# A change to a kernel

A Trainium2 kernel in raw Bass. Each change is traced through the code before it is run; then its result is given, and at the end why.

## The inputs

From the reference program:

~~~python
D_MODEL = 1024
BATCH = 1
SEQ = 1024
DEPTH = 2
CHUNK = 64
Q_BLOCK = 128
RMS_EPS = 1e-6
N_BUCKETS = 32
MAX_DISTANCE = 128
A_HEADS = 4
A_HEAD_DIM = 64
A_V_DIM = 2 * A_HEAD_DIM
A_WIDTH = A_HEADS * A_V_DIM
B_HEADS = 8
B_HEAD_DIM = 64
B_WIDTH = B_HEADS * B_HEAD_DIM
IDX_HEADS = 8
IDX_DIM = 64
TOPK_MAX = 256
BIAS_HEADS = A_HEADS + B_HEADS
L0_WIDTH = A_WIDTH + B_WIDTH
L0_SIZES = (A_HEADS * 2 * A_HEAD_DIM, A_HEADS * 2 * A_HEAD_DIM, A_WIDTH,
            B_WIDTH, B_HEAD_DIM, B_HEAD_DIM,
            IDX_HEADS * IDX_DIM, IDX_DIM, IDX_HEADS,
            L0_WIDTH)
L0_COLS = sum(L0_SIZES)
C_HEADS = 16
C_NOPE = 64
C_ROPE = 32
C_V = 64
Q_LORA = 384
KV_LORA = 256
C_WIDTH = C_HEADS * C_V
ROPE_THETA = 10000.0
L1_SIZES = (Q_LORA, KV_LORA, C_ROPE, C_WIDTH)
L1_COLS = sum(L1_SIZES)
N_EVEN = (DEPTH + 1) // 2
N_ODD = DEPTH // 2
DEPTH_2 = 1
HEAD_DIM = 64
MIX_WIDTH = D_MODEL
ATTN_WIDTH = MIX_WIDTH // 2
FOURIER_WIDTH = MIX_WIDTH - ATTN_WIDTH
Q_PER_KV = 4
def setup_inputs(seed=0):
    out = dict(first_inputs(seed))
    for name, value in second_inputs(seed + 1).items():
        if name != "x":
            out[name + "_2"] = value
    return out
def setup_inputs(seed=0):
    import zlib
    import numpy as np
    out = dict(_drawn_inputs(seed))
    spreads = {}
    factors = {'e_norm': 3.543,
     'e_lam_k1': 5.14,
     'e_lam_q2': 5.408,
     'e_subln': 7.591,
     'o_norm': 8.0,
     'o_q_norm': 8.0,
     'o_kv_norm': 8.0,
     'final_norm': 2.769,
     'rel_bias_2': 4.604,
     'b_ada_2': 3.554,
     'norm_mix_g_2': 8.0,
     'norm_ffn_g_2': 8.0,
     'b_fourier_2': 8.0,
     'q_norm_g_2': 8.0,
     'k_norm_g_2': 8.0,
     'sink_2': 8.0}
    for name, (base, spread) in spreads.items():
        noise = np.random.default_rng([zlib.crc32(name.encode()), seed]).standard_normal(out[name].shape)
        drawn = base * np.exp(spread * noise) if base else spread * noise
        out[name] = __import__('jax').numpy.asarray(drawn.astype(out[name].dtype))
    for name, factor in factors.items():
        out[name] = (out[name] * factor).astype(out[name].dtype)
    return out
~~~

## The kernel

This version passes the check below. Parts that the changes do not touch are left out, as marked.

~~~python
import math
from contextlib import ExitStack
import numpy as np
import concourse.bass as bass
from concourse import mybir
F32 = mybir.dt.float32
F32R = mybir.dt.float32r
I32 = mybir.dt.int32
U32 = mybir.dt.uint32
BF16 = mybir.dt.bfloat16
ALU = mybir.AluOpType
ACT = mybir.ActivationFunctionType
AX = mybir.AxisListType
P = 128
SEQ = 1024
D = 1024
NB = SEQ // P
KD = D // P
EPS = 1e-6
NEG = -1.0e30
TAKEN = -3.0e38
CHUNK = 64
TOPK = 256
A_HEADS, A_DIM, A_V = 4, 64, 128
B_HEADS, B_DIM = 8, 64
LAM_INIT = 0.8 - 0.6 * math.exp(-0.3 * 0)
C_HEADS, C_NOPE, C_ROPE, C_V = 16, 64, 32, 64
C_DIM = C_NOPE + C_ROPE
Q_LORA, KV_LORA = 384, 256
W_HEADS, W_KV, W_DIM = 8, 2, 64
EXPERTS, CAP, FF = 16, 128, 1024
REL_LEN, REL_ZERO = 512, 255
class Core:
    def __init__(self, nc, ctx):
        self.nc, self.ctx = nc, ctx
        self.scope = ctx
        self.taken = []
    def sb(self, name, shape, dtype=F32):
        return self.scope.enter_context(self.nc.sbuf_tensor(name, shape, dtype))
    def sem(self, name):
        self.taken.append(self.nc.alloc_semaphore(name=name))
        return self.taken[-1]
    def lasting_sems(self, name, n):
        return [self.nc.alloc_semaphore(name=f"{name}{i}") for i in range(n)]
    def clear_semaphores(self):
        self.nc.clear_and_free_semaphores(self.taken)
        self.nc.all_engine_barrier()
        self.taken = []
    def sems(self, name, n):
        return [self.sem(f"{name}{i}") for i in range(n)]
    def dram(self, name, shape):
        return self.nc.dram_tensor(name, shape, F32).ap()
class Chain:
    def __init__(self, core, name):
        self.sem, self.n, self.eng = core.sem(name), 0, None
    def note(self, ins):
        self.n += 1
        ins.then_inc(self.sem, 1)
    def wait(self):
        self.eng.wait_ge(self.sem, self.n)
    def __call__(self, ins):
        self.note(ins)
        self.wait()
def rows(ap):
    return ap.rearrange("(k p) n -> p k n", p=P)
class Tables:
    def __init__(self, k, a, t, onehot, band, lamv, lamp):
        self.nc, self.a, self.t, self.onehot, self.band, self.lamv, self.lamp = k.nc, a, t, onehot, band, lamv, lamp
        self.tab1 = k.sb("tab1", [32, 12])
# ... lines 70 to 81 stand in the diff
        e.dma_start(self.band, a["c_band"]).then_inc(in_, 16)
    def load_lambda(self, e):
        for i, n in enumerate(("e_lam_q1", "e_lam_k1", "e_lam_q2", "e_lam_k2")):
# ... lines 85 to 91 stand in the diff
        nc, link, ps, rows_ = self.nc, self.link, self.t.ps, self.t.bias_rows
        link.eng = e
        e.wait_ge(self.pe_, 2)
        link(nc.vector.tensor_copy(self.far[:], ps[0:12, 4, 0:1]))
        nc.vector.tensor_scalar(rows_[0:12, :], ps[0:12, 4, :], self.far[:], 8.0, ALU.subtract, ALU.mult).then_inc(self.ready, 1)
        nc.vector.scalar_tensor_tensor(rows_[32:40, :], ps[0:8, 5, :], 8.0, self.band, ALU.mult, ALU.add).then_inc(self.ready, 1)
    def dve_dots(self, e):
        nc, link = self.nc, self.link
        e.wait_ge(self.lam_in, 64)
        for i in range(2):
            ins = nc.vector.tensor_tensor_reduce(out=self.lamp, in0=self.lamv[:, 2 * i, :], in1=self.lamv[:, 2 * i + 1, :],
                                                 scale=1.0, scalar=0.0, op0=ALU.mult, op1=ALU.add,
                                                 accum_out=self.lamd[:, i:i + 1])
            link(ins) if i == 0 else ins.then_inc(self.dot, 1)
    def act(self, e):
        e.wait_ge(self.dot, 1)
        self.nc.scalar.activation(self.lamd[:, 2:4], self.lamd[:, 0:2], ACT.Exp).then_inc(self.ex, 1)
    def dve_lambda(self, e):
        nc, link, neg = self.nc, self.link, self.t.neglam
        e.wait_ge(self.ex, 1)
        link(nc.vector.tensor_tensor(neg[:], self.lamd[:, 3:4], self.lamd[:, 2:3], ALU.subtract))
        link(nc.vector.tensor_scalar(neg[:], neg[:], -LAM_INIT, None, ALU.add))
class Norm:
    BUFS = 3
    def __init__(self, k, tag, t, src, gain, hT, ndim=D, keep=None, banks=range(4), xbuf=None, junk=None):
        self.nc, self.t, self.src, self.gain, self.hT, self.ndim = k.nc, t, src, gain, hT, ndim
        self.keep, self.banks = keep, banks
        self.kc = ndim // P
        per = min(4, self.kc)
        self.parts = [(c, min(per, self.kc - c)) for c in range(0, self.kc, per)]
        self.NG = len(self.parts)
        if keep is None:
            self.xbuf = xbuf or [k.sb(f"{tag}_x{i}", [P, ndim]) for i in range(self.BUFS)]
            self.x_in = k.sems(f"{tag}_xin", self.BUFS)
        self.junk = k.sb(f"{tag}_junk", [P, ndim])[:] if junk is None else junk
        self.gcol = k.sb(f"{tag}_g", [P, self.kc])
        self.eps = k.sb(f"{tag}_eps", [P, 1])
        self.warm = k.sb(f"{tag}_warm", [P, 1])
        self.stat = k.sb(f"{tag}_stat", [P, 3, NB])
        self.g_in, self.eps_set = k.sem(f"{tag}_gin"), k.sem(f"{tag}_eps")
        self.squares = k.sem(f"{tag}_sq")
        self.root = k.sem(f"{tag}_root")
        self.scaled = k.sem(f"{tag}_scaled")
        self.turned, self.moved = k.sem(f"{tag}_turned"), k.sem(f"{tag}_moved")
        self.link = Chain(k, f"{tag}_chain")
    def X(self, b):
        return self.keep[:, b, :] if self.keep is not None else self.xbuf[b % self.BUFS][:]
    def load_gains(self, e):
        e.dma_start(self.gcol[:], self.gain).then_inc(self.g_in, 16)
    def load(self, e, b):
        last = b - self.BUFS
        if last >= 0:
            e.wait_ge(self.turned, (last + 1) * self.NG)
        e.dma_start(self.X(b), self.src[b * P:(b + 1) * P, :]).then_inc(self.x_in[b % self.BUFS], 16)
    def act(self, e, b):
        if b:
            e.wait_ge(self.squares, b)
        else:
            e.wait_ge(self.eps_set, 1)
            self.nc.scalar.activation(self.warm[:], self.eps[:], ACT.Sqrt)
        if self.keep is None:
            e.wait_ge(self.x_in[b % self.BUFS], 16 * (b // self.BUFS + 1))
        col = slice(b, b + 1)
        self.nc.scalar.activation(self.junk, self.X(b), ACT.Square, accum_out=self.stat[:, 0, col]).then_inc(self.squares, 1)
        e.wait_ge(self.squares, b + 1)
        self.nc.scalar.activation(self.stat[:, 1, col], self.stat[:, 0, col], ACT.Sqrt, bias=self.eps[:],
                                  scale=1.0 / self.ndim).then_inc(self.root, 1)
    def dve(self, e):
        for _ in self.dve_steps(e):
            pass
    def dve_steps(self, e):
        nc, link, stat = self.nc, self.link, self.stat
        link.eng = e
        nc.vector.memset(self.eps[:], EPS).then_inc(self.eps_set, 1)
        e.wait_ge(self.g_in, 16)
        for b in range(NB):
            e.wait_ge(self.root, b + 1)
# ... lines 169 to 181 left out
    def pe(self, e, b):
        e.wait_ge(self.scaled, b + 1)
        for i, (c, n) in enumerate(self.parts):
            g, nb = b * self.NG + i, len(self.banks)
            if g >= nb:
                e.wait_ge(self.moved, g - nb + 1)
            for j in range(n):
                last = self.nc.tensor.transpose(self.t.ps[:, self.banks[g % nb], j * P:(j + 1) * P],
                                                self.X(b)[:, (c + j) * P:(c + j + 1) * P], self.t.ident[:])
            last.then_inc(self.turned, 1)
class SummedNorm:
# ... lines 193 to 254 left out
        self.nc.scalar.activation(self.X(b), self.X(b), ACT.Copy, scale=self.stat[:, 1, b:b + 1]).then_inc(self.scaled, 1)
    def pe(self, e, b):
        e.wait_ge(self.scaled, b + 1)
        for i in range(self.NG):
            g = b * self.NG + i
            if g >= self.BANKS:
                e.wait_ge(self.moved, g - self.BANKS + 1)
            for j in range(4):
                c = 4 * i + j
                last = self.nc.tensor.transpose(self.t.ps[:, g % self.BANKS, j * P:(j + 1) * P], self.X(b)[:, c * P:(c + 1) * P],
                                                self.t.ident[:])
            last.then_inc(self.turned, 1)
# ... lines 267 to 284 left out
        high, low = (x[:, :, b * P:(b + 1) * P] for x in self.split)
# ... lines 286 to 326 left out
        self.kind, self.n, self.loads, self.put, self.slot, self.tile, self.of = kind, n, loads, put, slot, tile, of
# ... lines 328 to 333 left out
class Projection:
    def __init__(self, k, tag, t, hT, kc, strips, wbuf, banks, norm=None, sequence=None):
# ... lines 336 to 340 left out
        self.sequence = sequence or [(i, j) for i, s in enumerate(strips) for j in range(s.groups)]
        self.turn = {item: g for g, item in enumerate(self.sequence)}
# ... lines 343 to 356 left out
    def sp(self, e, after=(), before=None):
# ... lines 358 to 369 left out
    def order(self):
        done = 0 if self.norm else NB
        for i, j in self.sequence:
# ... lines 373 to 379 left out
    def pe(self, e):
        for item in self.order():
            if len(item) == 1:
                self.norm.pe(e, item[0])
            else:
                self.pe_group(e, *item)
    def pe_group(self, e, i, j):
# ... lines 387 to 389 left out
        if s.kind == "X":
            e.wait_ge(self.put, max(self.turn[s.of, j], g - len(self.banks)) + 1)
            for q in range(4):
                b = 4 * j + q
                last = nc.tensor.transpose(self.t.ps[:, bank, q * s.n:(q + 1) * s.n], s.tile[0:s.n, b * P:(b + 1) * P],
                                           self.t.ident[0:s.n, 0:s.n])
# ... lines 396 to 435 left out
class SplitProjection(Projection):
    def __init__(self, k, tag, t, strips, wide, raw, banks, norm, high_at, sequence=None, first=None):
        self.first = first
        high = [k.sb(f"{tag}_wh{i}", [P, KD, n], F32R) for i, n in enumerate(wide)]
        Projection.__init__(self, k, tag, t, None, KD, strips, high, banks, norm, sequence)
# ... lines 441 to 497 left out
    def dve_rows(self, e):
        norm = self.norm
        norm.dve_roots(e)
        norm.dve_scale_first(e)
        if self.first is not None:
            self.dve_low_half(e, 0, 0)
        for b in range(NB):
            norm.dve_move(e, b)
            if b < 2 and self.first is None:
                self.dve_low_half(e, 0, b)
            norm.dve_low(e, b)
            if b in (5, 6):
                self.dve_low_half(e, 1, b - 5)
# ... lines 511 to 599 left out
        self.out, self.after = out, after
# ... lines 601 to 606 left out
        self.n, self.bank, self.engine, self.moved, self.slot, self.used = n, 4 + n % 2, engine, moved, slot, used
class PairAttention:
# ... lines 609 to 616 left out
        sb, sem = k.sb, k.sem
# ... lines 618 to 704 left out
    def pe_turn(self, e, u, g):
        nc, pair = self.k.nc, self.pairs[u]
        c, n = pair.groups[g]
        for side in pair.sides:
# ... lines 709 to 714 left out
            for j in range(n):
                last = nc.tensor.transpose(self.t.ps[:, x.bank, j * P:(j + 1) * P],
                                           self.p[2 * (u % 2) + side][:, (c + j) * P:(c + j + 1) * P], self.t.ident[:])
            last.then_inc(self.turned, 1)
    def pe_sum(self, e, u):
# ... lines 720 to 724 left out
        if not pair.joined:
            e.wait_ge(self.inverse, self.inverse_by[u])
            nc.tensor.transpose(self.t.ps[:, 6, P:2 * P], self.over[u % 2][:], self.t.ident[:])
# ... lines 728 to 765 left out
    def pe(self, e):
        for far, nxt, cur in self.steps():
            groups = len(self.pairs[cur].groups) if cur is not None else 0
            first = [(far, 0)] if far is not None else []
            second = [(nxt, 1)] if nxt is not None else []
            if self.tiled and far in (0, 1):
                first, second = ([(0, 0), (0, 1)], []) if far == 0 else ([(1, 0)], [])
            if self.heads:
                self.pe_scores(e, *second, *first)
            if groups:
                self.pe_turn(e, cur, 0)
            if not self.heads:
                self.pe_scores(e, *(second + first if self.tiled else second))
            if groups > 1:
                self.pe_turn(e, cur, 1)
            if cur is not None:
                self.pe_turn_mix(e, cur)
                if self.rows:
                    self.rows.pe(e, self, cur)
                self.pe_pieces(e, self.pieces(cur))
            if not self.tiled:
                self.pe_scores(e, *first)
            if cur is not None:
                self.pe_sum(e, cur)
        if self.rows:
            self.rows.pe_end(e, self)
        else:
            self.pe_pieces(e, self.last_pieces())
    def pe_turn_mix(self, e, u):
# ... lines 795 to 800 left out
        for c in range(self.heads):
            last = self.k.nc.tensor.transpose(self.t.ps[:, x.bank, c * P:(c + 1) * P], self.mix[n % 2][:, c * P:(c + 1) * P],
                                              self.t.ident[:])
# ... lines 804 to 850 left out
    def act(self, e):
        self.k.nc.scalar.activation(self.warm[:], self.t.ident[:, 0:1], ACT.Exp)
# ... lines 853 to 872 left out
        if self.sums:
            for i in range(1 if self.sums.gain is None else 2):
                self.sums.act(e, self, NB - 2, i)
            self.k.nc.scalar.activation(self.warm[:], self.t.ident[:, 0:1], ACT.Sqrt)
# ... lines 877 to 885 left out
        S, top, far = self.S(u, side), st[:, 0, s], None
# ... lines 887 to 1020 left out
        self.high = k.sb("w_woh", [P, KD // 2, D], F32R)
# ... lines 1022 to 1033 left out
    def pe(self, e, n, h, c):
        first = c < self.FIRST
        if h == 0 and c == 0:
            e.wait_ge(self.fixed_lows, n + 1)
        if h == 0 and c == self.FIRST:
            if n == 0:
                e.wait_ge(self.lows, KD // 2)
            e.wait_ge(self.mix_lows, n + 1)
        i, cols = c % self.FIRST, slice(h * 512, (h + 1) * 512)
        xh, xl, wh, wl = (self.fixed_h, self.fixed_l, self.first_high, self.first_low) if first else (self.mix_h, self.mix_l, self.high, self.low)
        for part, (x, w) in enumerate(((xh, wh), (xh, wl), (xl, wh))):
            last = self.nc.tensor.matmul(self.t.ps[:, 7, :], x[:, i, :], w[:, i, cols], start=c == part == 0, stop=c == KD - 1 and part == 2)
        if h == 1 and c == self.FIRST - 1:
            last.then_inc(self.fixed_used, 1)
        return last
# ... lines 1049 to 1077 left out
class RowLogits:
# ... lines 1079 to 1101 left out
    def dve_start(self, e):
# ... lines 1103 to 1107 left out
        self.link(V.tensor_tensor(self.pick[:], t.ident[:, 0:EXPERTS], t.ident[:, 32:32 + EXPERTS], ALU.add))
        for i in (64, 96):
            self.link(V.tensor_tensor(self.pick[:], self.pick[:], t.ident[:, i:i + EXPERTS], ALU.add))
# ... lines 1111 to 1117 left out
    def turn(self, bank, y, i):
        for c in range(4 * i, 4 * i + 4):
            last = self.nc.tensor.transpose(self.t.ps[:, bank, (c % 4) * P:(c % 4 + 1) * P], y[:, c * P:(c + 1) * P], self.t.ident[:])
# ... lines 1121 to 1128 left out
    def pe(self, e, at, u):
        b = u // at.per - 2
        if b >= 0 and u % at.per == self.TURN:
            e.wait_ge(at.y_done, b + 1)
            for i in range(2):
                x = at.turns[u, "row", i]
                old = at.in_order[x.n - 2]
                e.wait_ge(at.moved[old.engine], old.moved)
                self.turn(x.bank, self.y[b], i).then_inc(at.turned, 1)
        elif b >= 0 and u % at.per == self.TURN + 1:
            x = at.turns[u, "part"]
            old = at.in_order[x.n - 2]
            e.wait_ge(at.moved[old.engine], old.moved)
            e.wait_ge(at.moved["act"], at.turns[u - 1, "row", 1].moved)
            for i in range(2):
                for g in range(4):
                    c = 4 * i + g
                    last = self.nc.tensor.matmul(self.t.ps[32 * g:32 * g + 32, x.bank, 0:P], self.wg[:, c, :], self.rT[b % 2][:, c, :],
                                                 start=i == 0, stop=i == 1)
            last.then_inc(at.turned, 1)
# ... lines 1149 to 1198 left out
    def act_end(self, e, at):
# ... lines 1200 to 1204 left out
        self.nc.scalar.activation(self.warm[:], self.t.ident[:, 0:1], ACT.Sqrt)
# ... lines 1206 to 1295 left out
class SplitNorm:
# ... lines 1297 to 1304 left out
        self.scaled, self.turned = k.sem("n0_scaled"), k.sem("n0_turned")
# ... lines 1306 to 1335 left out
    def pe(self, e, b):
        e.wait_ge(self.scaled, b + 1)
        for i in range(self.NG):
            g = b * self.NG + i
            if g >= 4:
                e.wait_ge(self.done, g - 3)
            for j in range(4):
                last = self.nc.tensor.transpose(self.t.ps[:, g % 4, j * P:(j + 1) * P], self.X(b)[:, (4 * i + j) * P:(4 * i + j + 1) * P],
                                                self.t.ident[:])
            last.then_inc(self.turned, 1)
    def parts(self, b, i):
        g = b * self.NG + i
        of = self.t.ps[:, g % 4, :].rearrange("p (c n) -> p c n", n=P)
# ... lines 1349 to 1359 left out
class SplitStrips:
    BANKS = range(4, 8)
    def __init__(self, k, t, norm, strips, slots, raw, own, sequence):
        self.k, self.t, self.norm, self.strips, self.slots, self.raw = k, t, norm, strips, slots, raw
        self.turn = {item: g for g, item in enumerate(sequence)}
# ... lines 1365 to 1373 left out
    def load_own(self, e, i):
        e.dma_start(self.own[i], rows(self.strips[i].loads[0][1])).then_inc(self.own_in, 16)
    def load(self, e, i):
        s, of = self.strips[i], rows(self.strips[i].loads[0][1])
# ... lines 1378 to 1402 left out
    def pe_group(self, e, i, j):
        nc, s, g = self.k.nc, self.strips[i], self.turn[i, j]
        bank = self.BANKS[g % 4]
        if s.kind == "X":
            e.wait_ge(self.put, max(self.turn[s.of, j], g - 4) + 1)
            for q in range(4):
                b = 4 * j + q
                last = nc.tensor.transpose(self.t.ps[:, bank, q * s.n:(q + 1) * s.n], s.tile[0:s.n, b * P:(b + 1) * P],
                                           self.t.ident[0:s.n, 0:s.n])
# ... lines 1412 to 1435 left out
class GateStrips:
    def __init__(self, k, tile, gateT_d):
        self.nc, self.tile, self.gateT_d = k.nc, tile, gateT_d
        self.ready, self.stored = k.sem("l0_gready"), k.lasting_sems("l0_gst", 2)
    def put(self, strip, start=None):
        def put(e, at, ps):
            n = 4 * strip + 2 * at[0] + at[1]
            if n == 0:
                start(e)
            if n >= 2:
                e.wait_ge(self.stored[n % 2], 16 * (n // 2))
            self.nc.scalar.activation(self.tile[n % 2], ps, ACT.Silu).then_inc(self.ready, 1)
            e.wait_ge(self.ready, n + 1)
            return self.nc.scalar.nop()
        return put
    def store(self, e, strip):
        for n in range(4 * strip, 4 * strip + 4):
            c, half = 2 * strip + n % 2, n % 4 // 2
            e.wait_ge(self.ready, n + 1)
            e.dma_start(self.gateT_d[4 * half:4 * half + 4, :, c, :].rearrange("j p n -> p j n"),
                        self.tile[n % 2].rearrange("p (j n) -> p j n", n=P)).then_inc(self.stored[n % 2], 16)
    def wait_stored(self, e):
        for i in range(2):
            e.wait_ge(self.stored[i], 16 * NB)
def layer0_project(k, a, t, early, qaT, kaT, va, qbT, kb, vw, sel, bias):
    nc = k.nc
    qiT, ki, relu = early.qiT, early.ki, early.relu
    W = a["e_w_in"][0]
    col = lambda c, n: [(0, W[:, c:c + n])]
    tables = Tables(k, a, t, sel[0:32, 0:REL_LEN], sel[0:8, REL_LEN:2 * REL_LEN], sel[:, 1024:1280].rearrange("p (i n) -> p i n", n=A_DIM), sel[:, 1280:1344])
    norm = SplitNorm(k, t, a["x"][0], a["e_norm"], early)
    slots = [[k.sb(f"l0_w{i}{part}", [P, KD, 256], F32R) for part in "hl"] for i in range(2)]
    slots += [early.slot, [early.key_high, early.key_low]]
    raw = [k.sb(f"l0_raw{i}", [P, KD // 2, 256]) for i in range(2)]
    gate = GateStrips(k, [t.bias_rows[:], k.sb("l0_gate", [P, 512])[:]], t.gateT_d)
    link = Chain(k, "l0_dve")
    best, minus = k.sb("l0_best", [P, 8]), k.sb("l0_minus", [P, 8])
    threshold = Threshold(k, BY_BITS, link, early.x[0][:, 16:].bitcast(BF16), early.x[1], minus)
    last_sel = sel[:, SEL_AT[NB - 1]:SEL_AT[NB - 1] + SEQ]
    logits, cut, used = k.sem("l0_logits"), k.sem("l0_relu"), k.sem("l0_relu_used")
    rows_sent = k.sem("l0_rows_sent")
    b_in, rel_out, weighed = k.sem("l0_bias_in"), k.sems("l0_rel_out", 2), k.sem("l0_weighed")
    work = [(b, h) for b in SEL_BLOCKS for h in range(8)]
    def rows_to_dram(e):
        e.wait_ge(tables.ready, 2)
        e.dma_start(t.rel_rows_d[0:12], t.bias_rows[0:12, :]).then_inc(rows_sent, 16)
        e.dma_start(t.rel_rows_d[12:20], t.bias_rows[32:40, :]).then_inc(rows_sent, 16)
    def spread_rows(e, n):
        table, h = divmod(4 * n, 12)
        e.wait_ge(rows_sent, 32)
        e.dma_start((t.rel1_d, t.rel2_d)[table][h:h + 4],
                    t.rel_rows_d[4 * n:4 * n + 4, :].unsqueeze(1).broadcast_to([4, P, REL_LEN])).then_inc(rel_out[table], 16)
    def rows_out(e):
        e.wait_ge(rows_sent, 32)
    VA0, KI, QI0, QI1, VA1, KB, QA0, QA1, G0, G1, KA0, KA1, QB0, QB1, G2, G3, WI, VB = range(18)
    strips = [
        Strip("K", 256, col(1024, 256), put_K(nc, va, 0, 256), 0),
        Strip("T", 72, col(2688, 72), put_twice(nc, ki, 8, last_sel), 3),
        Strip("T", 256, col(2176, 256), put_T(nc, qiT), 1),
        Strip("T", 256, col(2432, 256), put_T(nc, qiT, 2), 2),
        Strip("K", 256, col(1280, 256), put_K(nc, va, 256, 512), 1),
        Strip("T", P, col(2048, P), put_twice(nc, kb, 64, early.turned), 2),
        Strip("T", 256, col(0, 256), put_T(nc, qaT), 0),
        Strip("T", 256, col(256, 256), put_T(nc, qaT, 2), 1),
        Strip("T", 256, col(2760, 256), gate.put(0, rows_out), 0),
        Strip("T", 256, col(3016, 256), gate.put(1), 1),
        Strip("T", 256, col(512, 256), put_T(nc, kaT), 0),
        Strip("T", 256, col(768, 256), put_T(nc, kaT, 2), 1),
        Strip("T", 256, col(1536, 256), put_T(nc, qbT), 0),
        Strip("T", 256, col(1792, 256), put_T(nc, qbT, 2), 1),
        Strip("T", 256, col(3272, 256), gate.put(2), 0),
        Strip("T", 256, col(3528, 256), gate.put(3), 1),
        Strip("X", 8, [], put_turned(nc, vw, 64, 72), 2, last_sel, KI),
        Strip("X", 64, [], put_turned(nc, vw, 0, 64), 2, early.turned, KB),
    ]
    norms = lambda *b: [("norm", x) for x in b]
    group = lambda i, *j: [("group", (i, x)) for x in j]
# ... lines 1513 to 1519 stand in the diff
                *group(QI1, 2), *pair(18), *group(QI1, 3), *high(KB), *pair(20), *group(VA0, 3), *pair(22),
                *group(VA0, 4), *pair(24), *group(VA0, 5, 6), *pair(26), *group(VA0, 7), *high(QA0),
                *group(VA1, 0), *pair(28), *group(VA1, 1, 2), *pair(30), *group(VA1, 3, 4, 5, 6, 7), *high(QA1),
                *group(KB, 0), *pair(32), *group(KB, 1), *all_of(VB), *group(QA0, 0), *pair(34), *group(QA0, 1), *pair(36),
                *group(QA0, 2), *pair(38), *group(QA0, 3), *high(G0), *group(QA1, 0), *pair(40), *group(QA1, 1), *pair(42),
                *group(QA1, 2), *pair(44), *group(QA1, 3), *high(G1), *pair(46), *all_of(G0), *high(KA0), *all_of(G1), *high(KA1),
                *all_of(KA0), *high(QB0), *all_of(KA1), *high(QB1), *all_of(QB0), *high(G2), *all_of(QB1), *high(G3),
                *all_of(G2), *all_of(G3)]
    pr = SplitStrips(k, t, norm, strips, slots, raw, {KI: early.key_raw}, [x for what, x in sequence if what == "group"])
    def dve_add(e, n):
        score, part = sel[:, SEL_AT[SMALL]:SEL_AT[SMALL] + (SMALL + 1) * P], relu[n % 2][:, 0:(SMALL + 1) * P]
        e.wait_ge(cut, n + 1)
        if n == 0:
            e.wait_ge(pr.put, pr.turn[WI, 0] + 1)
            link(nc.vector.tensor_scalar(minus[:], vw[:, SMALL, 64:72], -1.0, None, ALU.mult))
            nc.vector.tensor_scalar(score, part, minus[:, 0:1], None, ALU.mult).then_inc(used, 1)
        else:
            e.wait_ge(used, n)
            nc.vector.scalar_tensor_tensor(score, part, minus[:, n:n + 1], score, ALU.mult, ALU.add).then_inc(used, 1)
    def act_weigh(e, n):
        b, h = work[n]
        part = relu[n % 2][:, 0:(b + 1) * P]
        e.wait_ge(cut, n + 1)
        if h == 0:
            e.wait_ge(pr.put, pr.turn[WI, b // 4] + 1)
        nc.scalar.activation(part, part, ACT.Copy, scale=vw[:, b, 64 + h:65 + h]).then_inc(weighed, 1)
    def pool_add(e, n):
        b, h = work[n]
        score, part = sel[:, SEL_AT[b]:SEL_AT[b] + (b + 1) * P], relu[n % 2][:, 0:(b + 1) * P]
        e.wait_ge(weighed, n - 7)
        e.wait_ge(used, n)
        if h == 0:
            nc.gpsimd.tensor_copy(score, part).then_inc(used, 1)
        else:
            nc.gpsimd.tensor_tensor(score, score, part, ALU.add).then_inc(used, 1)
    with ExitStack() as s:
        block = s.enter_context(nc.Block())
        @block.sync
        def _(e):
            norm.load(e, 0)
            norm.load_gains(e)
# ... lines 1561 to 1568 stand in the diff
            norm.load(e, 6)
            pr.load(e, QI1)
            norm.load(e, 7)
            tables.load_lambda(e)
            rows_to_dram(e)
            pr.load(e, VA1)
            pr.load(e, KB)
            pr.load(e, QA0)
            for n, i in enumerate((QA1, G0, G1, KA0)):
                spread_rows(e, n)
                pr.load(e, i)
            spread_rows(e, 4)
            gate.store(e, 0)
            pr.load(e, KA1)
            gate.store(e, 1)
            pr.load(e, QB0)
            pr.load(e, QB1)
            pr.load(e, G2)
            pr.load(e, G3)
            e.wait_ge(rel_out[0], 48)
            e.wait_ge(norm.turned, NB * norm.NG)
            e.wait_ge(pr.made, pr.turn[KI, 1] + 1)
            e.wait_ge(threshold.found, len(BY_BITS))
            e.dma_start(bias[:, :, :], offset_bias(t.rel1_d, range(12), P, 2 * P)).then_inc(b_in, 16)
            gate.store(e, 2)
            gate.store(e, 3)
        @block.gpsimd
        def _(e):
            for what, n in sequence:
                if what == "high":
                    pr.pool_low(e, n)
                if what == "logits" and n >= 8:
                    if n == 8:
                        e.wait_ge(tables.ready, 2)
                        e.wait_ge(tables.dot, 1)
                    pool_add(e, n)
            e.wait_ge(b_in, 16)
            nc.gpsimd.memset(bias[0:CHUNK, :, P + CHUNK:2 * P], NEG)
# ... lines 1607 to 1616 stand in the diff
                    pr.pe_group(e, *n)
                elif what == "logits" and n % 2 == 0:
                    b, h = work[n]
                    if n:
                        e.wait_ge(cut, n)
                    else:
                        e.wait_ge(norm.done, NB * norm.NG)
                    if b in (SMALL, NB // 2):
                        e.wait_ge(pr.put, pr.turn[QI0 if h < 4 else QI1, 2 * (b // 4) + h // 2 % 2] + 1)
                    width = (b + 1) * P
                    for c in range(0, width, 512):
                        c1 = min(c + 512, width)
                        for d in range(2):
                            half = slice(64 * d, 64 * d + 64)
                            last = nc.tensor.matmul(t.ps[:, 2 * d + c // 512, 0:c1 - c], qiT[half, h // 2, b * P:(b + 1) * P],
                                                    ki[half, 0, c:c1], start=True, stop=True)
                            if c1 == width:
                                last.then_inc(logits, 1)
        @block.scalar
        def _(e):
            tables.load(e)
            norm.act_square(e, 0)
            norm.act_square(e, 1)
            for what, n in sequence:
                if what == "high":
                    pr.act_high(e, n)
                elif what == "norm":
                    norm.act_high(e, n)
                    if n + 2 < NB:
                        norm.act_square(e, n + 2)
                elif what == "group":
                    if n == (KI, 1):
                        tables.act(e)
                    if n == (QB0, 0):
                        e.wait_ge(used, len(work))
                    pr.act_group(e, *n)
                else:
                    e.wait_ge(logits, n + 1)
                    if n >= 2:
                        e.wait_ge(used, n - 1)
                    width = (work[n][0] + 1) * P
                    nc.scalar.activation(relu[n % 2][:, 0:width],
                                         t.ps[:, 2 * (n % 2):2 * (n % 2) + 2, :].rearrange("p b n -> p (b n)")[:, 0:width],
                                         ACT.Relu).then_inc(cut, 1)
                    if n >= 8:
                        act_weigh(e, n)
        @block.vector
        def _(e):
            link.eng = norm.link.eng = e
            ROUNDS = lambda b: (P if b == SMALL else TOPK) // 8
            def hide(b):
                width = (b + 1) * P
                score = sel[:, SEL_AT[b]:SEL_AT[b] + width]
                e.wait_ge(used, 8 * (SEL_BLOCKS.index(b) + 1))
                link(nc.vector.memset(score[0:64, width - CHUNK:width], -NEG if b == SMALL else NEG))
                return score
            def top_k(b):
                score, few = hide(b), b == SMALL
                line = score[:, ::-1] if few else score
                for _ in range(ROUNDS(b)):
                    link(nc.vector.max(best[:], line))
                    link(nc.vector.match_replace(line, best[:], line, TAKEN))
# ... lines 1679 to 1688 stand in the diff
            for n in range(8):
                dve_add(e, n)
            top_k(SMALL)
            tables.dve_lambda(e)
            for b in SEL_BLOCKS[1:]:
                if b not in BY_BITS:
                    top_k(b)
            for b in BY_BITS:
                hide(b)
            threshold.dve(sel)
    return gate
def layer0_attend(k, a, t, qaT, kaT, va, qbT, kb, vw, sel, bias, gate):
    nc = k.nc
    with ExitStack() as scope:
        k.scope = scope
        wo = k.sb("l0_wo", [P, KD, D])
        xb = [k.sb(f"l0_xb{i}", [P, D]) for i in range(2)]
        gT = k.sb("l0_gT", [P, KD, P])
        subln = k.sb("l0_subln", [P, 1])
        sq = k.sb("l0_sq", [P, A_V])
        ms = k.sb("l0_ms", [P, 4, A_HEADS])
        w_in, gain_in = k.sem("l0_wo_in"), k.sem("l0_subln_in")
        x_in = k.sems("l0_x_in", 2)
        g_in = k.sems("l0_g_in", 2)
        squared, done, gained, ops = k.sem("l0_squared"), k.sem("l0_pool_done"), k.sem("l0_gained"), 0
        order = [0, NB - 1, *range(1, NB - 1)]
        early = k.lasting_sems("l0_early", 1)[0]
        def near(h, b):
            return (0, bias[:, h, P:2 * P]) if b == 0 else ((b - 1) * P, bias[:, h, :])
        def squares(e, n, h):
            part = at.mix[n % 2][:, h * A_V:(h + 1) * A_V]
            if n and h == 0:
                e.wait_ge(at.normed, n)
            V, link = nc.vector, at.link
            x, y, z = ms[:, 1, :], ms[:, 2, :], ms[:, 3, :]
            link(V.tensor_tensor_reduce(out=sq[:], in0=part, in1=part, scale=1.0, scalar=0.0,
                                        op0=ALU.mult, op1=ALU.add, accum_out=ms[:, 0, h:h + 1]))
            if h == A_HEADS - 1:
                link(V.tensor_scalar(x, ms[:, 0, :], 1.0 / A_V, EPS, ALU.mult, ALU.add))
                link(V.tensor_scalar(z.bitcast(I32), x.bitcast(I32), 1, None, ALU.logical_shift_right))
                V.tensor_scalar(y.bitcast(I32), z.bitcast(I32), -1.0, float(0x5F3759DF), ALU.mult, ALU.add).then_inc(squared, 1)
        def norm_a(e, n):
            V = nc.gpsimd
            x, y, z = ms[:, 1, :], ms[:, 2, :], ms[:, 3, :]
            def link(ins):
                nonlocal ops
                ops += 1
                ins.then_inc(done, 1)
                e.wait_ge(done, ops)
            e.wait_ge(squared, n + 1)
            for _ in range(3):
                link(V.tensor_tensor(z, y, y, ALU.mult))
                link(V.tensor_tensor(z, z, x, ALU.mult))
                link(V.tensor_scalar(z, z, -0.5, 1.5, ALU.mult, ALU.add))
                link(V.tensor_tensor(y, y, z, ALU.mult))
            mix = at.mix[n % 2][:].rearrange("p (h d) -> p h d", d=A_V)
            V.tensor_tensor(mix, mix, y.unsqueeze(2).broadcast_to([P, A_HEADS, A_V]), ALU.mult).then_inc(at.normed, 1)
        pairs = []
        for n, b in enumerate(order):
            q = slice(b * P, (b + 1) * P)
            w = (b + 1) * P
            halves = (slice(0, 64), slice(64, P))
            for h in range(A_HEADS):
                maps = [Map(qaT[r, h, q], kaT[r, h, 0:w], w, [near(h, b)]) for r in halves]
                pairs.append(Pair(b, maps, lambda c, _, h=h: va[:, c, h * A_V:(h + 1) * A_V], joined=True,
                                  out=(n % 2, slice(h * A_V, (h + 1) * A_V)), after=lambda e, n=n, h=h: squares(e, n, h)))
            for c in range(B_HEADS // 2):
                maps = []
                for i, r in enumerate(halves):
                    adds = [near(A_HEADS + 2 * c + i, b)]
                    if b in SEL_AT:
                        adds.append((0, sel[:, SEL_AT[b]:SEL_AT[b] + w]))
                    maps.append(Map(qbT[r, c, q], kb[r, 0, 0:w], w, adds))
                pairs.append(Pair(b, maps, lambda j, _: vw[:, j, 0:B_DIM], A_HEADS + c))
        def add_end(e, n, y):
            e.wait_ge(x_in[n % 2], 16 * (n // 2 + 1))
            return nc.gpsimd.tensor_tensor(y[:], y[:], xb[n % 2][:], ALU.add)
        at = PairAttention(k, "a0", t, pairs, A_DIM ** -0.5, True, lambda n, b, c: at.mixT[n % 2][:, c, :], wo,
# ... lines 1767 to 1858 left out
def layer1_project(k, a, t, scope, lat, qlT, klT, raw, early, before):
# ... lines 1860 to 1873 left out
    pr = SplitProjection(k, "l1", t, [
        Strip("K", nl // 2, [(0, W[:, 0:nl // 2])], put_K(nc, lat, 0, nl // 2)),
        Strip("K", nl // 2, [(0, W[:, nl // 2:nl])], put_K(nc, lat, nl // 2, nl)),
        Strip("T", 512, [(0, W[:, nl:nl + 512])], gate.put(0)),
        Strip("T", 512, [(0, W[:, nl + 512:nl + 1024])], gate.put(1)),
    ], (512, 512), raw, range(4, 8), norm, {(4,): 1, (1, 3): G0, (G0, 1): G1}, first=before.first)
    k.sb("n1_x0", [P, D])
    with ExitStack() as s:
# ... lines 1882 to 1899 left out
        def _(e):
            pr.dve_rows(e)
# ... lines 1902 to 1982 left out
    def pe(self, e, part):
        nc, n = self.nc, self.n // P
        e.wait_ge(self.one, 1)
        e.wait_ge(self.whole, part + 1)
        for j in range(n):
            at = self.COL + part * n + j
            last = nc.tensor.matmul(self.t.ps[:, self.BANK, at:at + 1], self.acc[part % 2][:, j * P:(j + 1) * P], self.ones[:],
                                    start=True, stop=True)
        last.then_inc(self.summed, 1)
# ... lines 1992 to 1995 left out
class HeadPairs:
# ... lines 1997 to 1999 left out
        sb, sem = k.sb, k.sem
# ... lines 2001 to 2185 left out
    def pe_project(self, e, f, bank):
# ... lines 2187 to 2199 left out
        else:
            e.wait_ge(self.tmp_low, c + 1)
            for b in range(4 * (i - 4), 4 * (i - 4) + 4):
                last = nc.tensor.transpose(t.ps[:, bank, b % 4 * P:(b % 4 + 1) * P],
                                           self.turn_in[:, b, :, :, :].rearrange("p h i n -> p (h i n)"), t.ident[:])
# ... lines 2205 to 2227 left out
    def pe_turn(self, e, u, g):
        nc = self.nc
        c, n = self.groups(u)[g]
        for side in range(2):
# ... lines 2232 to 2236 left out
            for j in range(n):
                last = nc.tensor.transpose(self.t.ps[:, 4 + x % 2, j * P:(j + 1) * P],
                                           self.p[2 * (u % 2) + side][:, (c + j) * P:(c + j + 1) * P], self.t.ident[:])
            last.then_inc(self.turned, 1)
    def pe_sum(self, e, u, ada):
# ... lines 2242 to 2247 left out
        nc.tensor.transpose(self.t.ps[:, 6, P:2 * P], self.over[u % 2], self.t.ident[:])
# ... lines 2249 to 2274 left out
    def pe(self, e, ada):
# ... lines 2276 to 2279 left out
        for i in range(2):
            for b in range(4 * i, 4 * i + 4):
                last = nc.tensor.transpose(t.ps[:, 4 + i, b % 4 * P:(b % 4 + 1) * P],
                                           self.kr[:, b, :, :].rearrange("p i n -> p (i n)"), t.ident[:])
# ... lines 2284 to 2366 left out
        for part, of in self.mix_parts(m):
            last = self.nc.scalar.activation(self.mixed_split[m % 2][0][:, part, :], of, ACT.Copy)
        last.then_inc(self.mix_high, 1)
    def act_square(self, of, i, col, cols=None):
        junk = self.t.ps[:, 4 - 4 * i:6 - 4 * i, :].rearrange("p b n -> p (b n)")[:, cols] if cols else self.t.ps[:, 4:6, :].rearrange("p b n -> p (b n)")
        return self.nc.scalar.activation(junk, of, ACT.Square, accum_out=self.t.sums[:, i, col:col + 1])
    def act(self, e, ada):
# ... lines 2374 to 2413 left out
        nc.scalar.activation(self.warm[:], t.ident[:, 0:1], ACT.Exp)
# ... lines 2415 to 2450 left out
        nc.scalar.activation(self.warm[:], t.ident[:, 0:1], ACT.Sqrt)
# ... lines 2452 to 2486 left out
        high, low = self.K[c % 2] if i < 2 else self.Q[c % 2]
# ... lines 2488 to 2533 left out
        for part, of in self.mix_parts(m):
# ... lines 2535 to 2664 left out
class ModulationRows:
# ... lines 2666 to 2670 left out
    def pe(self):
        self.nc.tensor.transpose(self.t.ps[0:self.NM, 7, 0:P], self.t.mod[:], self.t.ident[:]).then_inc(self.turned, 1)
# ... lines 2673 to 2713 left out
def mixing_project(k, a, t, scope, before, ufT, qtok, v, qT, kk, raw, bd, small, bcol):
# ... lines 2715 to 2730 left out
    pr = SplitProjection(k, "m", t, [
        Strip("K", 384, [(0, W[:, 512:896])], put_K(nc, qtok, 0, 384)),
        Strip("K", 384, [(0, W[:, 896:1280])], put_qkv),
        Strip("T", 512, [(0, W[:, 0:512])], put_T(nc, ufT)),
    ], (512, 384), raw, range(4, 8), norm, {(4,): QKV, (QKV, 1): U},
        [(i, j) for i in (Q, QKV) for j in range(NB)] + by_pair)
# ... lines 2737 to 2766 left out
    def _(e):
        def turn(b):
# ... lines 2769 to 2772 left out
            for p in range(4):
                nc.tensor.transpose(ps[:, at, p * P:(p + 1) * P], qtok[:, b, p * P:(p + 1) * P], t.ident[:])
            nc.tensor.transpose(ps[:, at + 1, 0:P], ktok[:, b, :], t.ident[:]).then_inc(turned, 1)
# ... lines 2776 to 2821 left out
    def _(e):
        link.eng = e
        pr.dve_rows(e)
# ... lines 2825 to 3063 left out
    def high(self, e, n):
        if n < self.N:
            i = n % self.SLOTS
            e.wait_ge(self.w_in[n % self.RAWS], 16 * (n // self.RAWS + 1))
            if n >= self.SLOTS:
                e.wait_ge(self.used, n - self.SLOTS + 1)
            self.nc.scalar.activation(self.w[i][0][:].rearrange("p k n -> p (k n)"),
                                      self.raw[n % self.RAWS].rearrange("p k n -> p (k n)"), ACT.Copy).then_inc(self.high_made, 1)
    def low(self, e, n, engine=None):
# ... lines 3073 to 3078 left out
def router_stage(k, a, t, keep, at, gate_w, token, weights, gather):
    nc, ps = k.nc, t.ps
    E, HALF = EXPERTS, NB // 2
    with ExitStack() as scope:
# ... lines 3083 to 3118 left out
        def _(e):
            e.wait_ge(soft, 1)
            for j in range(HALF):
                last = nc.tensor.transpose(ps[0:64, 0, j * P:(j + 1) * P], aff[:, j, :], t.ident[:])
            last.then_inc(turned, 1)
            e.wait_ge(chosen, 1)
            nc.tensor.transpose(ps[:, 3, 0:E], val[0:E, :], t.ident[0:E, 0:E])
            nc.tensor.transpose(ps[:, 3, E:2 * E], flip[0:E, 1, :], t.ident[0:E, 0:E])
            for i in range(2):
                last = nc.tensor.transpose(ps[:, 1, i * E:(i + 1) * E], flip[32:32 + E, i, :], t.ident[32:32 + E, 32:32 + E])
# ... lines 3129 to 3178 left out
def expert_stage(k, a, t, gate_w, token, gain, weights, room, gather, gathered):
# ... lines 3180 to 3185 left out
    with ExitStack() as scope:
# ... lines 3187 to 3239 left out
        def _(e):
            def turn_x(x):
                if x < EXPERTS:
# ... lines 3243 to 3248 left out
                    for c in range(KD):
                        last = nc.tensor.transpose(ps[:, 4 + c // 4, (c % 4) * P:(c % 4 + 1) * P], xg[:, c * P:(c + 1) * P], t.ident[:])
                        if c % 4 == 3:
                            last.then_inc(xturn, 1)
            def turn_h(x):
                e.wait_ge(hready, x + 1)
                for c in range(KD):
                    last = nc.tensor.transpose(ps[:, 2 + c // 4, (c % 4) * P:(c % 4 + 1) * P], h[:, c * P:(c + 1) * P], t.ident[:])
# ... lines 3257 to 3445 left out
def shared(k):
    t = Shared()
    t.ps = k.ctx.enter_context(k.nc.psum_tensor("ps", [P, 8, 512], F32))
    t.ident = k.sb("ident", [P, P])
# ... lines 3450 to 3461 left out
def constants():
    c = {"c_ident": np.eye(P, dtype=np.float32)}
# ... lines 3464 to 3518 left out
~~~

## The check

Each version is built for the chip and then run in the instruction-level simulator with its race detector on. The run must end, and the outputs must be finite and agree with the reference within bounds. A version can fail by a data race, a semaphore race, a deadlock, NaN or inf, wrong values, a read of memory that it has not written, or a refusal by the build. The simulator fills memory that was never written with NaN and refuses most reads of bytes that still belong to an earlier tile. The race detector takes semaphore waits and drains, with what follows from them, as order. Queue order serves between TensorE's matmuls and transposes, except in the row-tile case below; on another engine it does not order a compute instruction's write after an earlier compute instruction's read, whatever the distance. It also counts as data races, when nothing orders them, two engines on one PSUM bank and 32-partition quadrant, reads included; two matmuls from different row tiles of one tiling mode into one bank and quadrant; and two Pool instructions in which different Q7 cores both read or both write the same 16 partitions, the cores being counted from each operand's start partition. A wait on an engine's compute instruction covers its earlier compute instructions. Most reads of SBUF or PSUM bytes last written under another tensor's name are refused, padding included.

## Change 1, to the kernel above

~~~diff
--- before.py
+++ after.py
@@ -70,12 +70,13 @@
         self.tab2 = k.sb("tab2", [32, 8])
         self.far = k.sb("tab_far", [12, 1])
         self.lamd = k.sb("lamd", [P, 4])
+        self.ident_in = k.sem("tb_ident_in")
         self.in_, self.lam_in, self.pe_ = k.sem("tb_in"), k.sem("tb_lam_in"), k.sem("tb_pe")
         self.dot, self.ex, self.ready = k.sem("tb_dot"), k.sem("tb_exp"), k.sem("tb_rows")
         self.link = Chain(k, "tb_chain")
     def load(self, e):
         a, in_ = self.a, self.in_
-        e.dma_start(self.t.ident[:], a["c_ident"]).then_inc(in_, 16)
+        e.dma_start(self.t.ident[:], a["c_ident"]).then_inc(self.ident_in, 16)
         e.dma_start(self.onehot, a["c_onehot"]).then_inc(in_, 16)
         e.dma_start(self.tab1[:], a["rel_bias"]).then_inc(in_, 16)
         e.dma_start(self.tab2[:], a["rel_bias_2"]).then_inc(in_, 16)
@@ -85,7 +86,7 @@
             e.dma_start(self.lamv[:, i, :], self.a[n].broadcast_to([P, A_DIM])).then_inc(self.lam_in, 16)
     def pe(self, e):
         nc, ps = self.nc, self.t.ps
-        e.wait_ge(self.in_, 80)
+        e.wait_ge(self.in_, 64)
         nc.tensor.matmul(ps[0:12, 4, :], self.tab1[:], self.onehot, start=True, stop=True).then_inc(self.pe_, 1)
         nc.tensor.matmul(ps[0:8, 5, :], self.tab2[:], self.onehot, start=True, stop=True).then_inc(self.pe_, 1)
     def dve_rows(self, e):
@@ -1513,7 +1514,7 @@
     pair = lambda *n: [("logits", x + y) for x in n for y in range(2)]
     high = lambda i: [("high", i)]
     all_of = lambda i: group(i, *range(strips[i].groups))
-    sequence = [*high(VA0), *high(KI), *norms(0, 1), *group(VA0, 0), *norms(2), *high(QI0), *group(VA0, 1), *norms(3),
+    sequence = [*high(VA0), *norms(0, 1), *high(KI), *group(VA0, 0), *norms(2), *high(QI0), *group(VA0, 1), *norms(3),
                 *group(VA0, 2), *norms(4), *high(QI1), *group(KI, 0), *norms(5), *group(QI0, 0), *norms(6), *group(QI0, 1), *norms(7),
                 *group(QI1, 0), *group(QI1, 1), *group(WI, 0), *pair(0, 2, 4, 6, 8, 10),
                 *group(KI, 1), *pair(12), *group(QI0, 2), *group(WI, 1), *pair(14), *group(QI0, 3), *high(VA1), *pair(16),
@@ -1561,8 +1562,8 @@
             norm.load(e, 1)
             pr.load(e, VA0)
             norm.load(e, 2)
+            pr.load_own(e, KI)
             norm.load(e, 3)
-            pr.load_own(e, KI)
             norm.load(e, 4)
             pr.load(e, QI0)
             norm.load(e, 5)
@@ -1607,10 +1608,13 @@
             e.wait_ge(rel_out[1], 32)
         @block.tensor
         def _(e):
-            tables.pe(e)
             for what, n in sequence:
                 if what == "norm":
+                    if n == 0:
+                        e.wait_ge(tables.ident_in, 16)
                     norm.pe(e, n)
+                    if n == 0:
+                        tables.pe(e)
                 elif what == "group":
                     if pr.turn[n] < 2:
                         e.wait_ge(tables.ready, 2)
@@ -1679,10 +1683,11 @@
                 link(nc.vector.tensor_scalar(score, score, TAKEN / 2, NEG, ALU.is_lt if few else ALU.is_gt, ALU.mult))
             nc.vector.memset(norm.eps[:], EPS).then_inc(norm.eps_set, 1)
             norm.dve_scale(e, 0)
-            tables.dve_rows(e)
             norm.dve_scale(e, 1)
             for b in range(NB):
                 norm.dve_low(e, b)
+                if b == 0:
+                    tables.dve_rows(e)
                 if b + 2 < NB:
                     norm.dve_scale(e, b + 2)
             tables.dve_dots(e)
~~~

### Trace

1. Hunks in the diff's order.
- `Tables.__init__` gains semaphore `tb_ident_in`.
- `Tables.load`: the DMA into `t.ident` increments `ident_in` instead of `in_`.
- `Tables.pe`: the wait on `in_` goes from 80 to 64. Its matmuls write PSUM banks 4 and 5.
- `sequence`: `high(KI)` moves from before `norms(0, 1)` to after them. PE, ACT and Pool walk this list.
- SP: `pr.load_own(e, KI)` moves from after `norm.load(e, 3)` to before it.
- PE: `tables.pe` moves to after `norm.pe(e, 0)`, which is preceded by a wait for `ident_in` 16.
- DVE: `tables.dve_rows` moves from between the two first scales to after `norm.dve_low(e, 0)`.

2. Is 64 the full count of `in_`? The DMAs left on it are `onehot`, `tab1`, `tab2` and `band`: 4 × 16 = 64. The Trainium skill's DMA page says that only the full increment proves the data landed, and that DMAs sharing a semaphore make partial counts unsafe. Here 64 is the complete sum, so all four have landed. `band` is read by DVE after `pe_` reaches 2, and both `pe_` increments follow the 64 wait, so `band` is covered. `ident_in` carries exactly one DMA, and its value is 16.

3. Who reads `t.ident` in this block, and is each read ordered? The first reader is `norm.pe(e, 0)`, directly after `e.wait_ge(tables.ident_in, 16)`. The later readers are `norm.pe` for 1 to 7 and the X strips WI and VB, all on PE after that wait. `tables.pe` reads only `tab1`, `tab2` and `onehot`. The printed ACT, Pool and DVE code of this block does not read `ident`. Later stages run in other blocks. The wait covers every printed reader.

4. PSUM on PE. `norm.pe(e, 0)` has g = 0, 1 and writes banks 0 and 1; `norm.pe(e, 1)` writes 2 and 3. `tables.pe` between them writes bank 4 on partitions 0:12 and bank 5 on 0:8. Could a strip group overwrite banks 4 or 5 before DVE reads the rows? Groups use `BANKS[g % 4]` from 4: (VA0, 0) is turn 0, bank 4; (VA0, 1) is turn 1, bank 5. Both meet `if pr.turn[n] < 2: e.wait_ge(tables.ready, 2)`. `ready` reaches 2 only when both row instructions are complete, and the `far` copy was waited for by `link`. Turns 4 and 5 come later in PE order. DVE reads banks 4 and 5 while PE can only be transposing into banks 2 and 3, and ACT's first strip read needs group 0. No shared bank and quadrant arises.

5. Can the new order close a cycle? By hand:
- ACT issues the table loads, squares 0 and 1, then `high(VA0)`, `norm.act_high(0)`, square 2, `act_high(1)`, square 3, `high(KI)`.
- DVE: scale 0, scale 1, low 0, rows, scale 2, low 1.
- PE: ident, `scaled` >= 1, transposes 0, `in_` >= 64, matmuls, `scaled` >= 2, transposes 1, then group (VA0, 0) with `ready` >= 2.
Scale 0 and scale 1 depend on squares 0 and 1 and their loads, already issued. Low 0 follows ACT's high half of block 0, which follows transposes 0; PE reaches those without `ready`. Rows need `pe_` 2, which PE issues after transposes 0 without any wait on low 0. Transposes 1 have g = 2, 3, so the `g >= 4` wait is absent. Group (VA0, 0) gets `ready` from DVE, which needs nothing of that group. `norm.pe(e, 2)` has g = 4, 5 and waits for `done` 1 and 2, work on block 0; none of it needs group 0. The chain runs forward.

6. Does the moved `high(KI)` starve anyone? Pool sees only the high items: VA0, KI, QI0, the same relative order, so counts by order are unchanged. The first use of KI weights is `group(KI, 0)`, after `norms(4)`. ACT's `high(KI)` now comes behind squares 2 and 3, which need loads 2 and 3. SP issues load 2, own KI, load 3; the first-pass form has load 3 wait at most on a transposition of an earlier block, which needs no KI weights. The body of `SplitNorm.load` is left out. No printed line makes norm steps 0 and 1 depend on KI; the later ones stand behind `high(KI)` on ACT, and SP issues the own KI load before load 3.

7. Does `load_own` one place earlier overwrite live bytes? It carries no wait: `e.dma_start(self.own[i], ...)` into `early.key_raw`. Formerly any wait within `norm.load(e, 3)` came first. Sharing of `key_raw` with the x buffer of block 3 would have destroyed block 3 in the old order, since the own load came just behind the load of x 3. The `Early` layout is left out. On the printed side, nothing but table tiles and x blocks has been written by then, and the table tiles lie in `sel`, `ident`, `tab1` and `tab2`. Its reader waits on `own_in` in left-out lines the diff leaves alone.

8. DVE neighbours. Scale 0 and scale 1 are now adjacent, without the `link` of the `far` copy between. They use blocks 0 and 1 with their own stat columns; the `SplitNorm` bodies are left out. `dve_rows` sets its own `link.eng = e` and waits on `tb_chain`, which only DVE increments. After it comes scale 2, touching neither `rows_` nor banks 4 and 5. `rows_to_dram` on SP waits for `tables.ready` 2 after load 7 and `load_lambda`. Could loads up to 7 be needed for `ready`? They are issued before that wait, so it cannot hold them back.

9. Lambda and `sel` reuse. `onehot` and `band` sit in `sel` columns 0 to 1023. PE's first group comes after `ready` 2, so any strip result put into `last_sel` follows the reads of both. `dve_dots` remains after the loop. Pool's waits on `tables.ready` and `tables.dot` come at logits 8, late enough.

10. One more semaphore is allocated, freed with `taken`; small growth, though the full total cannot be formed. No instruction takes a new kind of operand. The riskiest new access is the transposition of block 0 reading `ident`, closed by the wait for `ident_in` 16; next is the bank 4 and 5 reuse, closed by the `ready` wait. The remaining risk lies in the hidden scale and `Early` lines. The forecast is a pass.

Verdict before the run: it passes the check (chance of passing: 87 in 100).

### Result

The version passed the check.

## Why change 1 passed

A near version failed with a data race:

~~~text
RaceCondition: Single-core race (core 0)
READ(ident) without proper synchronization with prior op WRITE(ident) that updates tb_in to 16, but this READ only waited on tb_in >= 0. The prior op is SDMA packets on HWDGE queue of Activation (qActDynamicHW) engines 0,1,2,3,4,5,6,7,8,9,10,11,12,13,14,15 (#0 on engine 0).
Prior Instruction I-2495 : ACT DMACopy out=[dt.float32@ident_set:[[128, 128], [1, 128]]] in=[dt.float32@in_c_ident_set:[[128, 128], [1, 128]]] queue=qActDynamicHW mode=Copy oob_is_err=True cce_op=AluOpType.bypass single_packet=False ant_dge_precooked=True  update:S[tb_in]+=16
[cut]
~~~

From that version to this one:

~~~diff
--- before.py
+++ after.py
@@ -71,4 +71,5 @@
         self.far = k.sb("tab_far", [12, 1])
         self.lamd = k.sb("lamd", [P, 4])
+        self.ident_in = k.sem("tb_ident_in")
         self.in_, self.lam_in, self.pe_ = k.sem("tb_in"), k.sem("tb_lam_in"), k.sem("tb_pe")
         self.dot, self.ex, self.ready = k.sem("tb_dot"), k.sem("tb_exp"), k.sem("tb_rows")
@@ -76,5 +77,5 @@
     def load(self, e):
         a, in_ = self.a, self.in_
-        e.dma_start(self.t.ident[:], a["c_ident"]).then_inc(in_, 16)
+        e.dma_start(self.t.ident[:], a["c_ident"]).then_inc(self.ident_in, 16)
         e.dma_start(self.onehot, a["c_onehot"]).then_inc(in_, 16)
         e.dma_start(self.tab1[:], a["rel_bias"]).then_inc(in_, 16)
@@ -86,5 +87,5 @@
     def pe(self, e):
         nc, ps = self.nc, self.t.ps
-        e.wait_ge(self.in_, 80)
+        e.wait_ge(self.in_, 64)
         nc.tensor.matmul(ps[0:12, 4, :], self.tab1[:], self.onehot, start=True, stop=True).then_inc(self.pe_, 1)
         nc.tensor.matmul(ps[0:8, 5, :], self.tab2[:], self.onehot, start=True, stop=True).then_inc(self.pe_, 1)
@@ -1610,4 +1611,6 @@
             for what, n in sequence:
                 if what == "norm":
+                    if n == 0:
+                        e.wait_ge(tables.ident_in, 16)
                     norm.pe(e, n)
                     if n == 0:
~~~

`tables.pe(e)` used to stand before the PE loop, so its `e.wait_ge(self.in_, 80)` stood ahead of every transpose. Five DMAs of 16 shared `in_`, so 80 also covered `t.ident`. The change lets `norm.pe(e, 0)` run first, and its transposes read `self.t.ident[:]`. The line that now orders that read is `e.wait_ge(tables.ident_in, 16)`, issued on PE when `n == 0`; exactly one DMA increments that semaphore. `tables.pe` then waits for 64, the full count of the four DMAs left on `in_`.

The near version still put the `ident` load on `in_` with the wait of 80 in `tables.pe`, and had no wait before `norm.pe`. Its message names `READ(ident)` against the `ident` DMA "that updates tb_in to 16", with the reader having waited only on `tb_in >= 0`. The reading instruction is cut off; it is likely the first transpose of block 0. The deciding rule, which the message applies, is that a read of what a DMA writes must be ordered behind that DMA's completion, which, as the DMA page of the Trainium skill states, its semaphore shows only at the full count; with no wait before `norm.pe`, as in the near version, PE had been shown nothing (`tb_in >= 0`). The reuse of banks 4 and 5 by the first two strip groups is still ordered by `e.wait_ge(tables.ready, 2)`, which the change leaves alone.

On a chip. No chip run of this version is shown, and a pass in the simulator leaves that open.

The trace in hindsight. The forecast was right. Step 3 decided it, with step 2's recount: 4 × 16 = 64 and one DMA of 16 on `ident_in`.
Step 6 says "Pool sees only the high items"; the Pool loop also runs `pool_add` for logits with `n >= 8`. The order of high items is still unchanged.
Step 7 says "nothing but table tiles and x blocks has been written by then"; `norm.load_gains(e)` and `pr.load(e, VA0)` are issued earlier on SP.
Steps 6, 7 and 8 rested on left-out bodies of `SplitNorm`, `SplitStrips` and the early buffers. The pass settles those doubts for the simulator: the earlier own load, the adjacent scales and the later `high(KI)`.

To carry over. When a wait-bearing block is moved behind other work on its engine, list every buffer its wait covered and check that each reader now ahead of it is still ordered behind a full-count wait.
